# A change to a kernel

A Trainium2 kernel in raw Bass. Each change is traced through the code before it is run; then its result is given, and at the end why.

## The inputs

From the reference program:

~~~python
D_MODEL = 1024
BATCH = 1
SEQ = 1024
DEPTH = 1
CHUNK = 64
Q_BLOCK = 128
EPS = 1e-6
N_HEADS = 8
QK_NOPE = 64
QK_ROPE = 32
QK_HEAD = QK_NOPE + QK_ROPE
V_HEAD = 64
Q_LORA = 256
KV_LORA = 128
ROPE_THETA = 10000.0
ATTN_WIDTH = N_HEADS * V_HEAD
SSM_WIDTH = 256
SSM_GROUP = 16
SSM_GROUPS = SSM_WIDTH // SSM_GROUP
SSM_STATE = 64
DT_MIN = 1e-3
DT_MAX = 1e-1
CONV_WIDTH = 256
CONV_K = 31
MIX_WIDTH = ATTN_WIDTH + SSM_WIDTH + CONV_WIDTH
IN_SIZES = [Q_LORA, KV_LORA, QK_ROPE, SSM_WIDTH, CONV_WIDTH, CONV_WIDTH]
IN_PROJ = sum(IN_SIZES)
IN_SPLITS = [int(v) for v in np.cumsum(IN_SIZES)[:-1]]
N_EGROUPS = 4
EXP_PER_GROUP = 8
N_EXPERTS = N_EGROUPS * EXP_PER_GROUP
TOP_K = 2
D_FF_E = 512
MOE_BLOCK = 128
kernel_name = "hybrid_mla_s5_conformer_hmoe"
~~~

The reference program's inputs, by name, type and shape:

~~~text
x: float32 [1, 1024, 1024]
positions: int32 [1, 1024]
mix_norm: float32 [1, 1024]
w_in: float32 [1, 1024, 1184]
q_a_norm: float32 [1, 256]
w_uq: float32 [1, 256, 768]
kv_a_norm: float32 [1, 128]
w_ukv: float32 [1, 128, 1024]
q_norm: float32 [1, 96]
k_norm: float32 [1, 96]
ssm_lam_re: float32 [1, 16, 64]
ssm_lam_im: float32 [1, 16, 64]
ssm_b_re: float32 [1, 16, 64, 16]
ssm_b_im: float32 [1, 16, 64, 16]
ssm_c_re: float32 [1, 16, 16, 64]
ssm_c_im: float32 [1, 16, 16, 64]
ssm_d: float32 [1, 16, 16]
ssm_log_dt: float32 [1, 16]
ssm_w_glu: float32 [1, 256, 256]
conv_dw_w: float32 [1, 31, 256]
conv_dw_b: float32 [1, 256]
conv_ln_w: float32 [1, 256]
conv_ln_b: float32 [1, 256]
out_norm: float32 [1, 1024]
w_out: float32 [1, 1024, 1024]
ffn_norm: float32 [1, 1024]
w_grp: float32 [1, 1024, 4]
b_grp: float32 [1, 4]
w_exp: float32 [1, 1024, 32]
b_exp: float32 [1, 32]
w1: float32 [1, 32, 1024, 512]
w3: float32 [1, 32, 1024, 512]
w2: float32 [1, 32, 512, 1024]
~~~

## The kernel

This version passes the check below. Parts that the changes do not touch are left out, as marked.

~~~python
from contextlib import ExitStack
import numpy as np
import concourse.bass as bass
from concourse import mybir
ALU = mybir.AluOpType
ACT = mybir.ActivationFunctionType
F32 = mybir.dt.float32
F32R = mybir.dt.float32r
I32 = mybir.dt.int32
U32 = mybir.dt.uint32
AX = mybir.AxisListType.X
P = 128
# ... lines 13 to 23 left out
def build(nc, x, positions, mix_norm, w_in, q_a_norm, w_uq, kv_a_norm, w_ukv, q_norm, k_norm,
# ... lines 25 to 27 left out
    T, D = x.shape[1], x.shape[2]
    NT, KC = T // P, D // P
    QL, KL = q_a_norm.shape[1], kv_a_norm.shape[1]
    QH = q_norm.shape[1]
    H = w_uq.shape[2] // QH
    RD, ND = QH - QH // 3 * 2, QH // 3 * 2
    HR = RD // 2
    VD = w_ukv.shape[2] // H - ND
# ... lines 36 to 43 left out
    FF = w1.shape[3]
# ... lines 45 to 53 left out
    AW = H * VD
    with ExitStack() as ctx:
# ... lines 56 to 63 left out
        def at(off, *dims, parts=P):
            n = int(np.prod(dims))
            assert off + n <= WORDS
            v = arena[0:parts, off:off + n]
            if len(dims) == 2:
                return v.rearrange("p (a b) -> p a b", b=dims[1])
            if len(dims) == 3:
                return v.rearrange("p (a b c) -> p a b c", b=dims[1], c=dims[2])
            if len(dims) == 4:
                return v.rearrange("p (a b c d) -> p a b c d", b=dims[1], c=dims[2], d=dims[3])
            return v
        def own(name, off, a, b, dt):
            t_ = nc.alloc_sbuf_tensor_at(name, [P, a * b], dt, offset=base + 4 * off)
            return t_[:, :].rearrange("p (a b) -> p a b", b=b)
        hT = at(0, KC, NT, P)
        win = at(8192, KC, NIN)
        PADW = T + TAPS - 1
        upad = at(17664, 2, PADW)
# ... lines 82 to 88 stand in the diff
        utok = at(S0 + 4096, G, STEP, C)
        U = at(S0 + 6144, G, NJ)
        toep = at(S0 + 8192, G, P)
        WT = at(S0 + 10240, 2, NPAIR, P)
        CL = at(S0 + 12288, 2, NPAIR, STEP + 1, C)
        W = at(S0 + 14592, 2, NPAIR, STEP, C)
        cosj = at(S0 + 16640, NPAIR, NJ)
        sinj = at(S0 + 17664, NPAIR, NJ)
        decay = at(S0 + 18688, NPAIR, NJ)
        Bz = at(S0 + 19712, 2, NPAIR, 2, C)
        CTt = at(S0 + 20224, 2, NPAIR, C)
        C2 = at(S0 + 20480, 2, P)
        Bb = at(S0 + 20736, 2, NPAIR, C)
        Hk = at(YT0, NPAIR, STEP, C, parts=2 * C)
        Braw = at(YT0 + 1024, 2, NPAIR, C)
        kst = at(YT0 + 1280, NT, RD)
# ... lines 105 to 112 stand in the diff
        yssm = at(S0 + 16640, NT, SW)
        zT = at(S0 + 6144, 2, T)
# ... lines 115 to 126 stand in the diff
        rot_dve = at(14336 + 2816, 2, NT, RD)
        qT = [at(S0 + 1024 * b, T) for b in range(2)]
# ... lines 129 to 140 stand in the diff
        w13 = [[own(f"w{1 + 2 * k}_{b}", 12288 + 12288 * b + EW * k, KC, FF, F32) for k in range(2)] for b in range(2)]
        w2s = [own(f"w2_{b}", 12288 + 12288 * b + 2 * EW, FC, D, F32) for b in range(2)]
        M0 = 36864
        xg = [at(M0 + 1024 * b, D) for b in range(2)]
        ye = [at(M0 + 4096 + 1024 * b, D) for b in range(2)]
        he = at(M0 + 6144, FF)
        xgTh, xgTl = own("xgT_high", M0 + 2048, KC, P, F32R), own("xgT_rest", M0 + 3072, KC, P, F32R)
        heTh, heTl = own("heT_high", M0 + 7168, FC, P, F32R), own("heT_rest", M0 + 6656, FC, P, F32R)
        w13h = [own(f"w{1 + 2 * k}_high", EW * k, KC, FF, F32R) for k in range(2)]
        w13l = [[own(f"w{1 + 2 * k}_rest_{b}", 12288 + 12288 * b + EW * k, KC, FF, F32R) for k in range(2)] for b in range(2)]
        w2h = own("w2_high", 2 * EW, FC, D, F32R)
        w2l = [own(f"w2_rest_{b}", 12288 + 12288 * b + 2 * EW, FC, D, F32R) for b in range(2)]
# ... lines 153 to 175 left out
        ident = sb("ident", [P, P])
        ones = sb("ones", [P, P])
        minus_half = sb("minus_half", [P, NT * H])
        before = sb("before", [P, P])
# ... lines 180 to 187 left out
        normc = sb("normc", [P, 2 * KC + 4])
        wr = sb("wr", [P, KC, EG + NE])
        brow = sb("brow", [P, EG + NE])
        lg = rope.rearrange("p a i d -> p (a i d)")[:, 0:NT * (EG + NE)].rearrange("p (i e) -> p i e", i=NT)
        st = sb("st", [P, 128])
        qks = sb("qks", [P, 2, NT, H])
        halfpi = sb("halfpi", [P, 1])
        lamc, sc = at(YT0 + 1536, 3, NPAIR), at(YT0 + 1560, 20, NPAIR)
        Lp, Lv = at(YT0 + 1720, 2, STEP + 1, NPAIR), at(YT0 + 1864, 2, STEP, NPAIR)
# ... lines 197 to 203 left out
        tokf = sb("tokf", [P, NT])
        ovi = sb("ovi", [1, OVF + 2], I32)
        dmask = sb("dmask", [2 * C, C])
        bns = sb("bns", [P, NT, 8])
# ... lines 208 to 213 stand in the diff
        out_d = out.rearrange("a t d -> (a t) d")
        w1_e = w1[0].rearrange("e (p c) f -> e p c f", p=P)
        w3_e = w3[0].rearrange("e (p c) f -> e p c f", p=P)
        w2_e = w2[0].rearrange("e (p c) d -> e p c d", p=P)
        def sems(text):
            return [sem(n) for n in text.split()]
        consts_made, ssm_par_in, small_par_in, row_par_in = sems("consts_made ssm_par_in small_par_in row_par_in")
        win_ag_in, win_rest_in, x01_in, x23_in, x45_in, x67_in = sems("win_ag_in win_rest_in x01_in x23_in x45_in x67_in")
        x_squared, x_rms, x_normed, win_scaled, win_ag_scaled, mix_norm_in, wproj_in = sems("x_squared x_rms x_normed win_scaled win_ag_scaled mix_norm_in wproj_in")
        wproj_scaled, lo_filled, lo_drained, hi_filled = sems("wproj_scaled lo_filled lo_drained hi_filled")
        hi_drained, trig_ready, trig_done, phase_ready = sems("hi_drained trig_ready trig_done phase_ready")
        tables_made, ssm_w_ready, ssm_c_ready, hk_saved = sems("tables_made ssm_w_ready ssm_c_ready hk_saved")
        toep_in, kst_out, kpe_in, upad_ready, ssm_x_ready = sems("toep_in kst_out kpe_in upad_ready ssm_x_ready")
        lat_squared, lat_rms, qk_saved, qk_squared = sems("lat_squared lat_rms qk_saved qk_squared")
# ... lines 228 to 237 stand in the diff
        expe_in, expe_done, picks_ready, ranks_filled = sems("expe_in expe_done picks_ready ranks_filled")
        slots_ready, tab_filled, tab_ready, ov_slots = sems("slots_ready tab_filled tab_ready ov_slots")
        ov_filled, ov_tab_ready = sems("ov_filled ov_tab_ready")
        ov_table, w1_a_in, w1_b_in, w3_a_in, w3_b_in = sems("ov_table w1_a_in w1_b_in w3_a_in w3_b_in")
        w2_a_in, w2_b_in = sems("w2_a_in w2_b_in")
        idxg_copied, idxs_copied, rows_a_in, rows_b_in = sems("idxg_copied idxs_copied rows_a_in rows_b_in")
        xgT_filled, xgT_saved, a_filled, silu_e, b_filled = sems("xgT_filled xgT_saved a_filled silu_e b_filled")
        he_ready, heT_filled, heT_saved, y_filled = sems("he_ready heT_filled heT_saved y_filled")
        y_saved_a, y_saved_v, y_a_out, y_b_out = sems("y_saved_a y_saved_v y_a_out y_b_out")
        ov_w1_a_in, ov_w1_b_in, ov_w3_a_in, ov_w3_b_in = sems("ov_w1_a_in ov_w1_b_in ov_w3_a_in ov_w3_b_in")
        out_stored = sem("out_stored")
        pool_seq, act_seq, dve_seq, pool_steps, head_seq = sems("pool_seq act_seq dve_seq pool_steps head_seq")
        w2h_ready, w2_split, heTh_saved, xgTh_saved = sems("w2h_ready w2_split heTh_saved xgTh_saved")
        w1h_ready, w3h_ready, w1_split, w3_split = sems("w1h_ready w3h_ready w1_split w3_split")
        W13H_READY, W13_SPLIT = (w1h_ready, w3h_ready), (w1_split, w3_split)
        conv_done, qk_mean, qk_root, heads_made = sems("conv_done qk_mean qk_root heads_made")
        X_IN = (x01_in, x23_in, x45_in, x67_in)
        W13_IN, W2_IN = ((w1_a_in, w3_a_in), (w1_b_in, w3_b_in)), (w2_a_in, w2_b_in)
        FILLED = (a_filled, b_filled)
        ROWS_IN, Y_OUT = (rows_a_in, rows_b_in), (y_a_out, y_b_out)
        ov_w2_a_in, ov_w2_b_in = sems("ov_w2_a_in ov_w2_b_in")
# ... lines 259 to 269 left out
        fills_of = [i // 4 + 1 for i in tile_of]
        first_fill = [sum(fills_of[:n]) for n in range(STEPS + 1)]
        FILLS = first_fill[STEPS]
# ... lines 273 to 278 stand in the diff
        def make_heads_part(eng, link, settle, hd, b, a, rot):
            mult, buf = ALU.mult, (qn, kn)[a][b]
            r = qks[:, a, :, bass.ds(hd, 1)]
            if settle:
                settle()
            if a == 0:
                link(eng.tensor_tensor(buf, qraw[:, :, bass.ds(hd * QH, QH)], r.to_broadcast([P, NT, QH]), mult))
            else:
                link(eng.tensor_tensor(buf[:, :, 0:ND], kraw[:, :, bass.ds(hd * ND, ND)], r.to_broadcast([P, NT, ND]), mult))
                if settle:
                    settle()
                link(eng.tensor_tensor(buf[:, :, ND:QH], kpe, r.to_broadcast([P, NT, RD]), mult))
            link(eng.tensor_tensor(buf, buf, qkw[:, a, :].unsqueeze(1).to_broadcast([P, NT, QH]), mult))
            link(eng.tensor_tensor(rot[:, 0], buf[:, :, ND:QH], rope[:, 0], mult))
            link(eng.tensor_tensor(rot[:, 1, :, 0:HR], buf[:, :, ND + HR:QH], rope[:, 1, :, 0:HR], mult))
            link(eng.tensor_tensor(rot[:, 1, :, HR:RD], buf[:, :, ND:ND + HR], rope[:, 1, :, HR:RD], mult))
            link(eng.tensor_tensor(buf[:, :, ND:QH], rot[:, 0], rot[:, 1], ALU.add))
        @block.sync
        def _(sp):
            def load_x(k):
                sp.dma_start(xin[k], x_s[:, 2 * k:2 * k + 2, :]).then_inc(X_IN[k], 16)
            load_x(0)
            with nc.allow_non_contiguous_dma(reason="parameters of a few KiB"):
                sp.dma_start(normc[:, 0:KC], mix_norm[0].rearrange("(c p) -> p c", p=P)).then_inc(mix_norm_in, 16)
# ... lines 303 to 306 left out
            with nc.allow_non_contiguous_dma(reason="parameters of a few KiB"):
                for k, lam in enumerate((lam_re, lam_im)):
                    sp.dma_start(lamc[:, k, :], lam[0].rearrange("(r h) s -> (h s) r", h=2)).then_inc(ssm_par_in, 16)
                for h in range(2):
                    sp.dma_start(lamc[h * S:(h + 1) * S, 2, :],
                                   log_dt[0, h:G:2].partition_broadcast(S)).then_inc(ssm_par_in, 16)
# ... lines 313 to 319 left out
            with nc.allow_non_contiguous_dma(reason="parameters of a few KiB"):
                for k, (v, n) in enumerate(((out_norm, KC), (q_a_norm, 2), (kv_a_norm, 1))):
                    o = (KC, 2 * KC, 2 * KC + 2)[k]
                    sp.dma_start(normc[:, o:o + n], v[0].rearrange("(c p) -> p c", p=P)).then_inc(small_par_in, 16)
# ... lines 324 to 330 left out
            sp.dma_start(wukv, w_ukv[0]).then_inc(wproj_in, 16)
# ... lines 332 to 337 left out
                                 ).then_inc(toep_in, 16)
            sp.wait_ge(lo_drained, F_U(NT - 1) + 1)
            sp.dma_start(kpe_d.rearrange("(p i) d -> p i d", i=NT), kst).then_inc(kst_out, 16)
# ... lines 341 to 355 stand in the diff
            for b in range(2):
                sp.wait_ge(H2_OUT[b], 8 * NT)
            sp.wait_ge(lg_filled, NT)
# ... lines 359 to 364 left out
            def next_up(b, e):
                sp.wait_ge(a_filled, e + 1)
                sp.dma_start(w13[b][0], w1_e[e + 2]).then_inc(W13_IN[b][0], 16)
                sp.wait_ge(b_filled, e + 1)
                sp.dma_start(w13[b][1], w3_e[e + 2]).then_inc(W13_IN[b][1], 16)
# ... lines 370 to 373 left out
            with sp.Fori(0, NE // 2 - 2) as it:
# ... lines 375 to 382 left out
            with sp.Fori(0, OVF // 2) as it:
                for b in range(2):
                    with sp.If(n_ov > 2 * it + b):
                        e = sp.value_load(ovi[0:1, bass.ds(2 * it + b, 1)], min_val=0, max_val=NE - 1)
                        sp.wait_ge(b_filled, 2 * it + (NE - 1 + b))
                        sp.dma_start(w13[b][0], w1_e[e]).then_inc(OV_W13_IN[b][0], 16)
                        sp.dma_start(w13[b][1], w3_e[e]).then_inc(OV_W13_IN[b][1], 16)
# ... lines 390 to 392 left out
        def _(pool):
            seq = [0]
            def link(ins):
                seq[0] += 1
                ins.then_inc(pool_seq, 1)
                pool.wait_ge(pool_seq, seq[0])
# ... lines 399 to 422 left out
            pool.tensor_tensor(dmask[:, :], ident[0:2 * C, 0:C], ident[0:2 * C, C:2 * C], ALU.add).then_inc(consts_made, 1)
# ... lines 424 to 427 left out
            with nc.allow_non_contiguous_dma(reason="parameters of a few KiB"):
                for k, v in enumerate((ln_w, ln_b)):
                    pool.dma_start(lnwb[:, k, :], v[0].partition_broadcast(P)).then_inc(row_par_in, 16)
                for k, v in enumerate((q_norm, k_norm)):
                    pool.dma_start(qkw[:, k, :], v[0].partition_broadcast(P)).then_inc(row_par_in, 16)
                pool.dma_start(wr[:, :, 0:EG], w_grp[0].rearrange("(p c) n -> p c n", p=P)).then_inc(row_par_in, 16)
                pool.dma_start(wr[:, :, EG:EG + NE], w_exp[0].rearrange("(p c) n -> p c n", p=P)).then_inc(row_par_in, 16)
                pool.dma_start(brow[:, 0:EG], b_grp[0].partition_broadcast(P)).then_inc(row_par_in, 16)
                pool.dma_start(brow[:, EG:EG + NE], b_exp[0].partition_broadcast(P)).then_inc(row_par_in, 16)
            for half in range(2):
                for m in range(2):
                    pool.wait_ge(lo_drained, F_AG(half, 2 * m + 1) + 1)
                    v = natural(upad[:, m, TAPS - 1:PADW], half)
                    pool.tensor_tensor(v, v, natural(sigT[:, m, :], half), ALU.mult).then_inc(upad_ready, 1)
# ... lines 442 to 444 left out
            pool.tensor_scalar(wukv, wukv, normc[:, 2 * KC + 2:2 * KC + 3], None, ALU.mult).then_inc(wproj_scaled, 1)
# ... lines 446 to 448 left out
            def square_qk(i):
# ... lines 450 to 455 left out
                pool.tensor_tensor(sqk[i % 2], kv, kv, ALU.mult).then_inc(qk_squared, 1)
# ... lines 457 to 459 left out
            link(pool.tensor_scalar(st[:, 112:112 + NT], bns[:, :, 7], 1.0, LN_EPS, ALU.mult, ALU.add))
            pool.tensor_tensor(st[:, 112:112 + NT], st[:, 112:112 + NT], minus_half[:, 0:NT], ALU.pow).then_inc(ln_rstd, 1)
# ... lines 462 to 469 left out
            pool.wait_ge(heads_made, 2)
            with pool.Fori(1, H // 2) as it:
                pool.wait_ge(qkT_made, 2 * it)
                for b in range(2):
# ... lines 474 to 476 left out
                        ins.then_inc(head_seq, 1)
                        pool.wait_ge(head_seq, (it - 1) * (2 * LINKS) + n[0])
                    for a in range(2):
# ... lines 480 to 489 stand in the diff
                pool.wait_ge(x2_squared, i + 1)
                rms(96 + i, 104 + i, D, 1, EPS, x2_rms)
            pool.wait_ge(out_filled, NT)
# ... lines 493 to 497 left out
            def gather(b, e):
# ... lines 499 to 501 left out
                pool.indirect_dma_start(out=xg[b], out_offset=None, in_=h2_d,
                                        in_offset=bass.IndirectOffsetOnAxis(ap=idx[:, b, 0:1], axis=0),
                                        bounds_check=T - 1, oob_is_err=False).then_inc(ROWS_IN[b], 16)
# ... lines 505 to 561 left out
        def _(act):
            seq = [0]
            def link(ins):
                seq[0] += 1
                ins.then_inc(act_seq, 1)
                act.wait_ge(act_seq, seq[0])
            def lo(n):
                return psum[:, n % 4, :]
            def save_xT(i):
                for k in range(2):
                    act.wait_ge(lo_filled, F_XT(i, k) + 1)
                    act.activation(hT[:, 4 * k:4 * k + 4, i, :], lo(F_XT(i, k)).rearrange("p (c j) -> p c j", c=4),
                                   ACT.Copy).then_inc(lo_drained, 1)
            def square_x(i):
# ... lines 576 to 579 left out
                act.activation(tmp, xin[i // 2][:, i % 2, :], ACT.Square, accum_out=st[:, i:i + 1]).then_inc(x_squared, 1)
            def scale_x(i):
                act.wait_ge(x_rms, i + 1)
                act.activation(xin[i // 2][:, i % 2, :], xin[i // 2][:, i % 2, :], ACT.Copy, scale=st[:, 8 + i:9 + i]).then_inc(x_normed, 1)
            def save_ag(half):
                for m in range(2):
# ... lines 586 to 590 left out
                    act.activation(natural(upad[:, m, TAPS - 1:PADW], half), lo(n + 1).rearrange("p (i j) -> p i j", i=4),
                                   ACT.Copy).then_inc(lo_drained, 1)
# ... lines 593 to 605 left out
            act.activation(cosj, cosj, ACT.Sin, scale=-TWO_PI_SAFE, bias=halfpi[:, 0:1]).then_inc(tables_made, 1)
            act.wait_ge(rope_ang, 1)
            for k in range(2):
                act.activation(rope[:, k, :, HR:RD], rope[:, k, :, 0:HR], ACT.Sin,
                               **(dict(scale=-1.0, bias=halfpi[:, 0:1]) if k == 0 else {})).then_inc(rope_made, 1)
# ... lines 611 to 620 left out
            for i in range(NT):
# ... lines 622 to 624 left out
                act.activation(utok[:, :, i, :], lo(n)[:, RD:RD + SW].rearrange("p (g c) -> p g c", c=C),
                               ACT.Copy).then_inc(lo_drained, 1)
# ... lines 627 to 636 left out
            for half in range(2):
                for m in range(3):
# ... lines 639 to 641 left out
                    act.activation(natural(dst, half), lo(n).rearrange("p (i j) -> p i j", i=4), ACT.Copy).then_inc(lo_drained, 1)
# ... lines 643 to 647 left out
            act.activation(st[:, 16:16 + 2 * NT], lo(F_SSQ)[:, 0:2 * NT], ACT.Copy).then_inc(lo_drained, 1)
            act.wait_ge(lat_rms, 2)
            def save_qkv(i):
                for k in range(2):
                    n = F_QKV(i, k)
                    act.wait_ge(lo_filled, n + 1)
                    act.activation(qraw[:, i, k * 384:k * 384 + 384], lo(n)[:, 0:384], ACT.Copy,
                                   scale=st[:, 32 + i:33 + i]).then_inc(lo_drained, 1)
# ... lines 656 to 692 left out
            act.activation(at(14336 + 2816, 2 * NT * H), qks.rearrange("p a i h -> p (a i h)"), ACT.Sqrt).then_inc(qk_root, 1)
# ... lines 694 to 700 left out
            for i in range(NT):
                last = act.activation(ctok[:, i, :], ctok[:, i, :], ACT.Copy, scale=st[:, 72 + i:73 + i])
# ... lines 703 to 705 left out
            for i in range(NT):
                link(act.activation(tmp[:, 0:SW], sout[:, i, :], ACT.Square, accum_out=st[:, 48 + i:49 + i]))
            act.sem_inc(mid_squared, 1)
            def save_yT(r, c0):
                act.wait_ge(hi_filled, r + 1)
                for k in range(4):
                    last = act.activation(yT[:, c0:c0 + 2].rearrange("p c (k i) j -> p k i c j", k=4)[:, k],
                                          psum[:, 4 + k, :].rearrange("p (i c j) -> p i c j", i=2, c=2), ACT.Copy)
# ... lines 714 to 716 left out
            for i in range(NT):
                last = act.activation(sout[:, i, :], sout[:, i, :], ACT.Copy, scale=st[:, 56 + i:57 + i])
            link(last)
            act.sem_inc(mid_scaled, 1)
# ... lines 721 to 727 stand in the diff
                    act.wait_ge(qkT_made, 2 * it + (b + 1))
                    last = act.activation(kT[b][0:QH, :].rearrange("p (k n) -> p k n", k=2), psum[0:QH, 4 * b + 2:4 * b + 4, :], ACT.Copy)
                    last.then_inc(kT_saved, 1)
                def exponentials(n):
# ... lines 732 to 736 left out
                    act.activation(prob[n % 2][:, 0:L], psum[:, 2 * (n % 2):2 * (n % 2) + 2, :].rearrange("p a n -> p (a n)")[:, 0:L],
                                   ACT.Exp, bias=a[:, 0:1], accum_out=a[:, 1:2]).then_inc(p_ready, 1)
# ... lines 739 to 742 left out
                for n in range(STEPS):
                    for f in range(first_fill[n], first_fill[n + 1]):
                        if not by_dve[f]:
                            act.wait_ge(pT_filled, itF + (f + 1))
                            w = min(4, tile_of[n] + 1 - 4 * (f - first_fill[n]))
                            if f >= 4:
                                act.wait_ge(pv_done, itF + (f - 3))
                            act.activation(probT[f % 4][:, 0:w, :], psum[:, 4 + f % 2, 0:w * P].rearrange("p (a n) -> p a n", n=P),
# ... lines 751 to 769 stand in the diff
                act.activation(expg[:, i0:i1], expg[:, i0:i1], ACT.Exp).then_inc(expg_done, 1)
                act.wait_ge(expe_in, part + 1)
                act.activation(expe[:, i0:i1], expe[:, i0:i1], ACT.Exp).then_inc(expe_done, 1)
            for i in range(NT):
                act.wait_ge(x2_ready, i + 1)
                link(act.activation(junk, x2[:, i, :], ACT.Square, accum_out=st[:, 96 + i:97 + i]))
                act.sem_inc(x2_squared, 1)
                act.wait_ge(h2T_filled, i + 1)
                act.activation(h2T.rearrange("p (k c) n -> p k (c n)", k=2), psum[:, 4:6, :], ACT.Copy).then_inc(h2T_saved, 1)
# ... lines 779 to 781 left out
            def high_xgT(e):
                act.wait_ge(xgT_filled, e + 1)
                act.activation(xgTh.rearrange("p c n -> p (c n)"), psum[:, 3:5, :].rearrange("p k n -> p (k n)"),
                               ACT.Copy).then_inc(xgTh_saved, 1)
# ... lines 786 to 790 left out
            def high_heT(e):
                act.wait_ge(heT_filled, e + 1)
                act.activation(heTh.rearrange("p c n -> p (c n)"), psum[:, 2, :], ACT.Copy).then_inc(heTh_saved, 1)
            def save_y(b, e):
                act.wait_ge(idxs_copied, e + 1)
                act.wait_ge(y_filled, e + 1)
                act.activation(ye[b][:, 0:512], psum[:, 5, :], ACT.Copy, scale=idx[:, 2 + b, 1:2].bitcast(F32)).then_inc(y_saved_a, 1)
            def high_w13(k, b, e, h, arrived, n):
# ... lines 799 to 803 left out
                act.activation(w13h[k][:, c, :], w13[b][k][:, c, :], ACT.Copy).then_inc(W13H_READY[k], 1)
            def high_w2(b, e, h, arrived, n):
# ... lines 806 to 810 left out
                act.activation(w2h[:, c, :], w2s[b][:, c, :], ACT.Copy).then_inc(w2h_ready, 1)
            act.wait_ge(out_stored, 16 * NT)
            act.wait_ge(out_filled, NT)
# ... lines 814 to 863 left out
        def _(dve):
            seq = [0]
            def link(ins):
                seq[0] += 1
                ins.then_inc(dve_seq, 1)
                dve.wait_ge(dve_seq, seq[0])
# ... lines 870 to 877 left out
            M_, A_, S_ = ALU.mult, ALU.add, ALU.subtract
            def scale_w_in(arrived, c0, c1, done):
# ... lines 880 to 882 left out
                last.then_inc(done, 1)
# ... lines 884 to 1103 left out
            link(dve.reduce_sum(st[:, 120:120 + NT], kp2, AX))
            tt(qks[:, 1], qks[:, 1], st[:, 120:120 + NT].unsqueeze(2).to_broadcast([P, NT, H]), A_)
            dve.sem_inc(qk_summed, 1)
            qk_f, qkr = qks.rearrange("p a i h -> p (a i h)"), at(14336 + 2816, 2 * NT * H)
            ts(qk_f, qk_f, 1.0 / QH, EPS, M_, A_)
# ... lines 1109 to 1116 left out
            for b in range(2):
                for a in range(2):
                    make_heads_part(dve, link, None, b, b, a, rot_dve)
                    if (b, a) == (0, 0):
                        dve.wait_ge(sigm_done, 1)
                        tt(sout, sout, yssm, M_)
# ... lines 1123 to 1129 stand in the diff
                    dve.tensor_copy(qT[b][0:QH, :].rearrange("p (k n) -> p k n", k=2),
                                    psum[0:QH, 4 * b:4 * b + 2, :]).then_inc(qT_saved, 1)
                def row_max(n):
                    i = tile_of[n]
# ... lines 1134 to 1138 left out
                def save_o(n):
# ... lines 1140 to 1144 left out
                    dve.tensor_scalar(otok[:, tile_of[n], bass.ds((2 * it + n // NT) * VD, VD)],
                                      psum[:, 6 + n % 2, 0:VD], a[:, 2:3], None, M_).then_inc(o_saved, 1)
# ... lines 1147 to 1150 left out
                for n in range(STEPS):
# ... lines 1152 to 1156 left out
                                dve.wait_ge(pv_done, itF + (f - 3))
                            dve.tensor_copy(probT[f % 4][:, 0:w, :], psum[:, 4 + f % 2, 0:w * P].rearrange("p (a n) -> p a n", n=P)
                                            ).then_inc(pT_saved_v, 1)
                    if n + 2 < STEPS:
# ... lines 1161 to 1168 stand in the diff
            def choose(part):
                i0, i1 = ROUTE[part]
                n_t = i1 - i0
                gl, el = lg[:, i0:i1, 0:EG], lg[:, i0:i1, EG:EG + NE].rearrange("p t (g k) -> p t g k", g=EG)
# ... lines 1173 to 1176 left out
                def first_max(hot, top, x_, n_):
                    link(dve.reduce_max(top, x_, AX))
                    tt(hot, x_, over(top, n_), ALU.is_equal)
# ... lines 1180 to 1184 left out
                tt(eg, gl, over(gmx, EG), S_)
# ... lines 1186 to 1203 left out
                dve.wait_ge(expg_done, part + 1)
                link(dve.reduce_sum(t_, eg, AX))
                dve.wait_ge(expe_done, part + 1)
# ... lines 1207 to 1210 left out
            def place(part):
# ... lines 1212 to 1217 left out
                dve.wait_ge(ranks_filled, part + 1)
                tt(wk, pk, psum[:, 2 * part, 0:n_t * NE].rearrange("p (t e) -> p t e", e=NE).unsqueeze(1).to_broadcast(every), M_)
                link(dve.reduce_sum(order, wk, AX))
                ts(bk, order, 63.5, 1.0 / P, S_, M_)
                ts(bk, bk, ROUND, None, A_)
                ts(bk, bk, ROUND, None, S_)
# ... lines 1224 to 1233 left out
                v_ = psum[:, bank, 0:2 * (c1 - c0)].rearrange("p (v b) -> p v b", v=2)
                ts(tabi[:, c0:c1, 0], v_[:, 0, :], SKIP_ROW, None, A_)
                link(dve.tensor_copy(tabf[:, c0:c1, 1], v_[:, 1, :]))
            ts(tokf[:, :], toki[:, :], -SKIP_ROW, None, A_)
# ... lines 1238 to 1244 stand in the diff
                if i >= 2:
                    dve.wait_ge(H2_OUT[i % 2], 16 * (i // 2))
                    dve.wait_ge(h2T_filled, i - 1)
                qc = "p (q c) -> p q c"
                dve.scalar_tensor_tensor(h2[i % 2].rearrange("p (c q) -> p q c", c=KC), x2[:, i, :].rearrange(qc, c=KC),
                                         st[:, 104 + i:105 + i], fnorm.rearrange(qc, c=KC), M_, M_).then_inc(h2_ready, 1)
# ... lines 1251 to 1258 left out
            ts(nov, nov, ROUND + 1.0, 0.0, S_, ALU.max)
# ... lines 1260 to 1262 left out
            def rest_heT(e):
                dve.wait_ge(heTh_saved, e + 1)
                dve.tensor_tensor(heTl.rearrange("p c n -> p (c n)"), psum[:, 2, :],
                                  heTh.rearrange("p c n -> p (c n)").bitcast(F32), S_).then_inc(heT_saved, 1)
            def rest_xgT(e):
                dve.wait_ge(xgTh_saved, e + 1)
                dve.tensor_tensor(xgTl.rearrange("p c n -> p (c n)"), psum[:, 3:5, :].rearrange("p k n -> p (k n)"),
                                  xgTh.rearrange("p c n -> p (c n)").bitcast(F32), S_).then_inc(xgT_saved, 1)
            def rest_w13(k, b, e):
                for h in range(2):
                    c = slice(h * KC // 2, (h + 1) * KC // 2)
                    dve.wait_ge(W13H_READY[k], 2 * e + (h + 1))
                    dve.tensor_tensor(w13l[b][k][:, c, :], w13[b][k][:, c, :], w13h[k][:, c, :].bitcast(F32),
                                      S_).then_inc(W13_SPLIT[k], 1)
            def rest_w2(b, e):
                for h in range(2):
                    c = slice(h * FC // 2, (h + 1) * FC // 2)
                    dve.wait_ge(w2h_ready, 2 * e + (h + 1))
                    dve.tensor_tensor(w2l[b][:, c, :], w2s[b][:, c, :], w2h[:, c, :].bitcast(F32), S_).then_inc(w2_split, 1)
# ... lines 1282 to 1287 left out
            def save_y(b, e):
                dve.wait_ge(idxs_copied, e + 1)
                dve.wait_ge(y_filled, e + 1)
                dve.tensor_scalar(ye[b][:, 512:D], psum[:, 6, :], idx[:, 2 + b, 1:2].bitcast(F32), None, M_).then_inc(y_saved_v, 1)
# ... lines 1292 to 1355 left out
        def _(pe):
# ... lines 1357 to 1481 left out
            with pe.Fori(0, H // 2) as it:
                it16, itF = pe.snap(STEPS * it), pe.snap(FILLS * it)
                ita, itv = pe.snap(saved_a[FILLS] * it), pe.snap(saved_v[FILLS] * it)
                for b in range(2):
                    pe.wait_ge(heads_made, 2 * it + (b + 1))
# ... lines 1487 to 1489 left out
                    last.then_inc(qkT_made, 1)
                def scores(n):
                    b, i = n // NT, tile_of[n]
                    if n % NT == 0:
                        pe.wait_ge(qT_saved, 2 * it + (b + 1))
                        pe.wait_ge(kT_saved, 2 * it + (b + 1))
# ... lines 1496 to 1507 left out
                def turn_probs(n):
                    pe.wait_ge(p_ready, it16 + (n + 1))
                    for f in range(first_fill[n], first_fill[n + 1]):
                        if f < 2:
                            pe.wait_ge(qT_saved, 2 * it + 2)
# ... lines 1513 to 1515 left out
                        for j in range(j0, min(j0 + 4, tile_of[n] + 1)):
                            last = pe.transpose(psum[:, 4 + f % 2, (j - j0) * P:(j - j0 + 1) * P], prob[n % 2][:, j * P:(j + 1) * P], ident[:, :])
                        last.then_inc(pT_filled, 1)
                def values(n):
                    i = tile_of[n]
                    if n < 2:
                        pe.wait_ge(kT_saved, 2 * it + 2)
                    else:
                        pe.wait_ge(o_saved, it16 + (n - 1))
                    for f in range(first_fill[n], first_fill[n + 1]):
                        saved(f, n)
                        j0 = 4 * (f - first_fill[n])
                        for j in range(j0, min(j0 + 4, i + 1)):
                            last = pe.matmul(psum[:, 6 + n % 2, 0:VD], probT[f % 4][:, j - j0, :],
                                             vtok[:, j, bass.ds((2 * it + n // NT) * VD, VD)], start=(j == 0), stop=(j == i))
# ... lines 1531 to 1533 left out
                for n in range(STEPS):
                    turn_probs(n)
                    if n + 2 < STEPS:
                        scores(n + 2)
                    if n >= 1:
# ... lines 1539 to 1553 stand in the diff
                    pe.wait_ge(lg_saved, i - 1)
                for c in range(KC):
                    last = pe.matmul(psum[:, 6 + i % 2, 0:EG + NE], h2T[:, c, :], wr[:, c, :], start=(c == 0), stop=(c == KC - 1))
                last.then_inc(lg_filled, 1)
            def ranks(part):
                i0, i1 = ROUTE[part]
                pe.wait_ge(picks_ready, part + 1)
                o = psum[:, 2 * part, 0:(i1 - i0) * NE]
                pe.matmul(o, before[:, :], both[:, i0:i1].rearrange("p t e -> p (t e)"), start=True, stop=False)
                last = pe.matmul(o, ones[:, :], prior[:, i0:i1].rearrange("p t e -> p (t e)"), start=False, stop=True)
                if part == 1:
                    last = pe.matmul(psum[:, 3, 0:NE], ones[:, :], prior[:, NT, :], start=True, stop=True)
                last.then_inc(ranks_filled, 1)
            def table(part):
                i0, i1 = ROUTE[part]
                pe.wait_ge(slots_ready, part + 1)
# ... lines 1570 to 1574 left out
            def overflow_table():
                pe.wait_ge(ov_slots, 1)
                for i in range(NT):
                    for k in range(2):
# ... lines 1579 to 1602 stand in the diff
                if i >= 1:
                    logits(i - 1)
            turn_h2(NT - 1)
            logits(NT - 1)
# ... lines 1607 to 1609 left out
            def turn_rows(b, e, gathers):
                pe.wait_ge(ROWS_IN[b], gathers)
                for c in range(KC):
                    last = pe.transpose(psum[:, 3 + c // 4, (c % 4) * P:(c % 4 + 1) * P], xg[b][:, c * P:(c + 1) * P], ident[:, :])
                last.then_inc(xgT_filled, 1)
            def up(k, b, e):
                parts = ((xgTh, w13h[k]), (xgTl, w13h[k]), (xgTh, w13l[b][k]))
                for c in range(KC):
                    if c % (KC // 2) == 0:
                        pe.wait_ge(W13_SPLIT[k], 2 * e + (1 + 2 * c // KC))
                    for n, (x_, w_) in enumerate(parts):
                        last = pe.matmul(psum[:, k, :], x_[:, c, :], w_[:, c, :], start=(c == 0 and n == 0), stop=(c == KC - 1 and n == 2))
# ... lines 1622 to 1627 left out
            def down(b, e):
# ... lines 1629 to 1632 left out
                parts = ((heTh, w2h), (heTl, w2h), (heTh, w2l[b]))
# ... lines 1634 to 1696 left out
~~~

## The check

Each version is built for the chip and then run in the instruction-level simulator with its race detector on. The run must end, and the outputs must be finite and agree with the reference within bounds. A version can fail by a data race, a semaphore race, a deadlock, NaN or inf, wrong values, a read of memory that it has not written, or a refusal by the build. The simulator fills memory that was never written with NaN and refuses most reads of bytes that still belong to an earlier tile.

## Change 1, to the kernel above

~~~diff
--- before.py
+++ after.py
@@ -82,7 +82,7 @@
         cqT = at(19772, 2, T)
         ckvT = at(21820, T)
         kpe = at(22844, NT, RD)
-        S0, YT0 = 23100, 44092
+        S0, YT0 = 23104, 44096
         xin = [at((S0, S0 + 2048, S0 + 4096, YT0 + 2048)[k], 2, D) for k in range(4)]
         wuq = at(S0 + 2048, 2, H * QH)
         wglu = at(S0 + 3584, 2, SW)
@@ -105,8 +105,8 @@
         sigT = at(19772, 2, T)
         sqc = at(14336, 3, T)
         cacc = at(YT0 + 2048, 2, T)
-        wukv = at(48188, H * (ND + VD))
-        tmp = at(49212, 1024)
+        wukv = at(48192, H * (ND + VD))
+        tmp = at(49216, 1024)
         Vrot = at(S0 + 4096, 2, NPAIR, NJ)
         Zs = at(S0 + 10240, 2, NPAIR, NJ)
         Xp = at(S0 + 4096, 2, NPAIR, NJ)
@@ -115,12 +115,13 @@
         sout = at(S0 + 8192, NT, SW)
         cperm = at(S0 + 14592, 2, NT, P)
         ctok = at(S0, NT, CW)
-        yT = at(YT0, 4, NT, P)
+        yTr = own("yT_raw", YT0, 4, NT * P, F32)
+        yT = yTr.rearrange("p c (i j) -> p c i j", j=P)
         qraw = at(0, NT, H * QH)
         kraw = at(6144, NT, H * ND)
         vtok = at(10240, NT, H * VD)
         qn = [at(14336 + 768 * b, NT, QH) for b in range(2)]
-        kn = [at(14336 + 1536, NT, QH), at(S0 + 12032, NT, QH)]
+        kn = [at(14336 + 1536, NT, QH), at(48192, NT, QH)]
         sqq = [at(14336 + 1280 * b, H, QH) for b in range(2)]
         sqk = [at(14336 + 1280 * b + 768, H, ND) for b in range(2)]
         rot = at(14336 + 2304, 2, NT, RD)
@@ -129,12 +130,16 @@
         kT = [at(S0 + 2048 + 1024 * b, T) for b in range(2)]
         prob = [at(S0 + 4096 + 1024 * b, T) for b in range(2)]
         probT = [at((S0 + 6144, S0 + 6656, S0 + 7168, 17664)[b], 4, P) for b in range(4)]
-        otok = at(S0 + 7936, NT, AW)
-        wout = at(35900, KC, D)
-        oT = at(0, 4, NT, P)
+        otok = at(31648, NT, AW)
+        OC = AW // P
+        wYr, wOr = own("wout_y_raw", 35904 + OC * D, 4, D, F32), own("wout_o_raw", 35904, OC, D, F32)
+        yTh, yTl = own("yT_high", 0, 4, NT * P, F32R), own("yT_rest", YT0, 4, NT * P, F32R)
+        wYh, wYl = own("wout_y_high", 18432, 4, D, F32R), own("wout_y_rest", 35904 + OC * D, 4, D, F32R)
+        wOh, wOl = own("wout_o_high", 12288, OC, D, F32R), own("wout_o_rest", 35904, OC, D, F32R)
+        oTh, oTl = own("oT_high", 23456, OC, NT * P, F32R), own("oT_rest", 27552, OC, NT * P, F32R)
         x2 = at(4096, NT, D)
-        h2 = [at(32768, D), at(49212, D)]
-        junk = at(48188, D)
+        h2 = [at(32768, D), at(49216, D)]
+        junk = at(48192, D)
         h2T = at(33792, KC, P)
         fnorm = at(34816, D)
         EW = KC * FF
@@ -208,6 +213,7 @@
         psum = ctx.enter_context(nc.psum_tensor("psum", [P, 8, 512], F32))
         kpe_d = nc.dram_tensor("kpe_scratch", [T, RD], F32).ap()
         h2_d = nc.dram_tensor("h2_scratch", [T, D], F32).ap()
+        orms_d = nc.dram_tensor("orms_scratch", [T, 1], F32).ap()
         x_s = x.rearrange("a (p i) d -> (a p) i d", i=NT)
         out_s = out.rearrange("a (p i) d -> (a p) i d", i=NT)
         h2_s = h2_d.rearrange("(p i) d -> p i d", i=NT)
@@ -228,10 +234,13 @@
         qk_summed, rope_ang, rope_made, ln_stats, ln_rstd = sems("qk_summed rope_ang rope_made ln_stats ln_rstd")
         ln_done, z_ready, sigm_done, glu_done, mid_squared = sems("ln_done z_ready sigm_done glu_done mid_squared")
         mid_rms, mid_scaled, mid_done, wout_in = sems("mid_rms mid_scaled mid_done wout_in")
-        wout_scaled, qkT_made, qT_saved, kT_saved = sems("wout_scaled qkT_made qT_saved kT_saved")
+        y_part_high, y_part_split, wo_high, wo_split = sems("y_part_high y_part_split wo_high wo_split")
+        oT_high, y_out_filled, y_out_saved, orms_out, orms_in = sems("oT_high y_out_filled y_out_saved orms_out orms_in")
+        x_tail, fnorm_in = sems("x_tail fnorm_in")
+        qkT_made, qT_saved, kT_saved = sems("qkT_made qT_saved kT_saved")
         s_filled, s_masked, s_max, p_ready, pT_filled = sems("s_filled s_masked s_max p_ready pT_filled")
         pT_saved_a, pT_saved_v, pv_done, sum_inv, o_saved = sems("pT_saved_a pT_saved_v pv_done sum_inv o_saved")
-        o_squared, o_rms, o_scaled, oT_filled, oT_saved = sems("o_squared o_rms o_scaled oT_filled oT_saved")
+        o_squared, o_rms, oT_filled, oT_saved = sems("o_squared o_rms oT_filled oT_saved")
         x_again, out_filled, x2_ready, x2_squared, x2_rms = sems("x_again out_filled x2_ready x2_squared x2_rms")
         h2_ready, h2_a_stored, h2_b_stored, h2T_filled = sems("h2_ready h2_a_stored h2_b_stored h2T_filled")
         h2T_saved, lg_filled, lg_saved, expg_in, expg_done = sems("h2T_saved lg_filled lg_saved expg_in expg_done")
@@ -273,6 +282,8 @@
         by_dve = [f % 3 == 2 for f in range(FILLS)]
         saved_a = [sum(not v for v in by_dve[:f]) for f in range(FILLS + 1)]
         saved_v = [sum(by_dve[:f]) for f in range(FILLS + 1)]
+        Y_PIECE_AT = {1: 0, 2: 1, 4: 2, 6: 3, 8: 4, 10: 5, 11: 6, 12: 7}
+        PIECES = len(Y_PIECE_AT)
         block = ctx.enter_context(nc.Block())
         def natural(view, half):
             return view.rearrange("p (j i) -> p i j", i=NT)[:, half * 4:half * 4 + 4, :]
@@ -341,15 +352,28 @@
             sp.wait_ge(kst_out, 16)
             sp.dma_start(kpe, kpe_d.rearrange("(i p) d -> p i d", p=P)).then_inc(kpe_in, 16)
             sp.wait_ge(mid_done, 1)
-            sp.dma_start(wout, w_out[0].rearrange("(c p) n -> p c n", p=P)).then_inc(wout_in, 16)
+            w_out_c = w_out[0].rearrange("(c p) n -> p c n", p=P)
+            sp.dma_start(wYr, w_out_c[:, OC:KC, :]).then_inc(wout_in, 16)
+            sp.dma_start(wOr, w_out_c[:, 0:OC, :]).then_inc(wout_in, 16)
+            sp.wait_ge(heads_made, H)
+            sp.dma_start(x2[:, 0:NT - 2, :], x_s[:, 0:NT - 2, :]).then_inc(x_again, 16)
             sp.wait_ge(o_saved, H * NT)
-            sp.dma_start(x2, x_s).then_inc(x_again, 16)
+            sp.dma_start(x2[:, NT - 2:NT, :], x_s[:, NT - 2:NT, :]).then_inc(x_tail, 16)
+            sp.wait_ge(o_rms, 1)
+            with nc.allow_non_contiguous_dma(reason="one word per token"):
+                sp.dma_start(orms_d.rearrange("(i p) a -> p (i a)", p=P), st[:, 88:88 + NT]).then_inc(orms_out, 16)
+            sp.wait_ge(orms_out, 16)
+            sp.dma_start(st[:, 120:120 + NT], orms_d.rearrange("(p i) a -> p (i a)", i=NT)).then_inc(orms_in, 16)
             sp.wait_ge(oT_filled, NT)
-            sp.dma_start(fnorm, ffn_norm[0].partition_broadcast(P)).then_inc(x_again, 16)
-            for b in range(2):
-                sp.dma_start(w13[b][0], w1_e[b]).then_inc(W13_IN[b][0], 16)
-                sp.dma_start(w13[b][1], w3_e[b]).then_inc(W13_IN[b][1], 16)
-            for i in range(NT):
+            sp.dma_start(fnorm, ffn_norm[0].partition_broadcast(P)).then_inc(fnorm_in, 16)
+            sp.wait_ge(y_out_filled, NT)
+            sp.dma_start(w13[0][1], w3_e[0]).then_inc(W13_IN[0][1], 16)
+            for i in range(NT):
+                if i == NT - 1:
+                    sp.wait_ge(out_filled, NT)
+                    sp.dma_start(w13[0][0], w1_e[0]).then_inc(W13_IN[0][0], 16)
+                    sp.dma_start(w13[1][0], w1_e[1]).then_inc(W13_IN[1][0], 16)
+                    sp.dma_start(w13[1][1], w3_e[1]).then_inc(W13_IN[1][1], 16)
                 sp.wait_ge(h2_ready, i + 1)
                 sp.dma_start(h2_s[:, i, :], h2[i % 2]).then_inc(H2_OUT[i % 2], 16)
                 sp.dma_start(out_s[:, i, :], x2[:, i, :]).then_inc(out_stored, 16)
@@ -480,10 +504,6 @@
                         make_heads_part(pool, hlink, settle, 2 * it + b, b, a, rot)
                     assert n[0] == (b + 1) * LINKS
                     pool.sem_inc(heads_made, 1)
-            pool.wait_ge(wout_in, 16)
-            for c in range(KC):
-                last = pool.tensor_scalar(wout[:, c, :], wout[:, c, :], normc[:, KC + c:KC + c + 1], None, ALU.mult)
-            last.then_inc(wout_scaled, 1)
             pool.wait_ge(o_squared, NT)
             rms(80, 88, AW, NT, EPS, o_rms)
             for i in range(NT):
@@ -721,7 +741,18 @@
             save_yT(R_SOUT, 0)
             act.wait_ge(hi_drained, R_SOUT + 1)
             act.sem_inc(mid_done, 1)
-            with act.Fori(0, H // 2) as it:
+            def high_y_piece(k):
+                c = k % 4
+                if k < 4:
+                    if k == 0:
+                        act.wait_ge(wout_in, 32)
+                    act.activation(wYh[:, c, :], wYr[:, c, :], ACT.Copy,
+                                   scale=normc[:, KC + OC + c:KC + OC + c + 1]).then_inc(y_part_high, 1)
+                else:
+                    if k == 4:
+                        act.wait_ge(heads_made, H)
+                    act.activation(yTh[:, c, :], yTr[:, c, :], ACT.Copy).then_inc(y_part_high, 1)
+            def attend(it, last_pair):
                 it16, itF = act.snap(STEPS * it), act.snap(FILLS * it)
                 ita, itv = act.snap(saved_a[FILLS] * it), act.snap(saved_v[FILLS] * it)
                 def save_kT(b):
@@ -751,19 +782,24 @@
                                            ACT.Copy).then_inc(pT_saved_a, 1)
                     if n + 2 < STEPS:
                         exponentials(n + 2)
+                    if last_pair and n in Y_PIECE_AT:
+                        high_y_piece(Y_PIECE_AT[n])
+            with act.Fori(0, H // 2 - 1) as it:
+                attend(it, False)
+            with act.Fori(H // 2 - 1, H // 2) as it:
+                attend(it, True)
             act.wait_ge(o_saved, H * NT)
             for i in range(NT):
-                link(act.activation(prob[0][:, 0:AW], otok[:, i, :], ACT.Square, accum_out=st[:, 80 + i:81 + i]))
+                link(act.activation(tmp[:, 0:AW], otok[:, i, :], ACT.Square, accum_out=st[:, 80 + i:81 + i]))
             act.sem_inc(o_squared, NT)
-            act.wait_ge(o_rms, 1)
-            for i in range(NT):
-                act.activation(otok[:, i, :], otok[:, i, :], ACT.Copy, scale=st[:, 88 + i:89 + i]).then_inc(o_scaled, 1)
             for i in range(NT):
                 act.wait_ge(oT_filled, i + 1)
-                for c in range(4):
-                    last = act.activation(oT[:, c, :, 16 * i:16 * i + 16].rearrange("p i j -> p j i"),
-                                          psum[:, i % 4, c * P:(c + 1) * P].rearrange("p (j i) -> p j i", i=NT), ACT.Copy)
-                last.then_inc(oT_saved, 1)
+                for c in range(OC):
+                    last = act.activation(oTh[:, c].rearrange("p (i j) -> p j i", i=NT)[:, 16 * i:16 * i + 16, :],
+                                          psum[:, 4 + i % 4, c * P:(c + 1) * P].rearrange("p (j i) -> p j i", i=NT), ACT.Copy)
+                last.then_inc(oT_high, 1)
+                if i < OC:
+                    act.activation(wOh[:, i, :], wOr[:, i, :], ACT.Copy, scale=normc[:, KC + i:KC + i + 1]).then_inc(wo_high, 1)
             def gate_exponentials(part):
                 i0, i1 = ROUTE[part]
                 act.wait_ge(expg_in, part + 1)
@@ -1123,7 +1159,16 @@
                         dve.sem_inc(glu_done, 1)
                 dve.sem_inc(heads_made, 1)
             dve.wait_ge(mid_done, 1)
-            with dve.Fori(0, H // 2) as it:
+            def rest_y_piece(k):
+                c = k % 4
+                dve.wait_ge(y_part_high, k + 1)
+                if k < 4:
+                    dve.scalar_tensor_tensor(wYl[:, c, :], wYr[:, c, :], normc[:, KC + OC + c:KC + OC + c + 1],
+                                             wYh[:, c, :].bitcast(F32), M_, S_).then_inc(y_part_split, 1)
+                else:
+                    dve.tensor_tensor(yTl[:, c, :], yTr[:, c, :], yTh[:, c, :].bitcast(F32),
+                                      S_).then_inc(y_part_split, 1)
+            def attend(it, last_pair):
                 it16, itF = dve.snap(STEPS * it), dve.snap(FILLS * it)
                 def save_qT(b):
                     dve.wait_ge(qkT_made, 2 * it + (b + 1))
@@ -1161,8 +1206,35 @@
                         row_max(n + 2)
                     if n >= 1:
                         save_o(n - 1)
+                    if last_pair and n - 1 in Y_PIECE_AT:
+                        rest_y_piece(Y_PIECE_AT[n - 1])
                 save_o(STEPS - 1)
-            dve.wait_ge(x_again, 16 * 2)
+            with dve.Fori(0, H // 2 - 1) as it:
+                attend(it, False)
+            with dve.Fori(H // 2 - 1, H // 2) as it:
+                attend(it, True)
+            def out_bank(i):
+                return psum[:, 2 * (i % 2):2 * (i % 2) + 2, :]
+            dve.wait_ge(x_again, 16)
+            for i in range(NT):
+                if i == NT - 2:
+                    dve.wait_ge(x_tail, 16)
+                dve.wait_ge(y_out_filled, i + 1)
+                xi = x2[:, i, :].rearrange("p (a n) -> p a n", a=2)
+                dve.tensor_tensor(xi, xi, out_bank(i), A_).then_inc(y_out_saved, 1)
+                dve.wait_ge(oT_high, i + 1)
+                for c in range(OC):
+                    part = oTh[:, c].rearrange("p (i j) -> p j i", i=NT)[:, 16 * i:16 * i + 16, :]
+                    last = dve.tensor_tensor(oTl[:, c].rearrange("p (i j) -> p j i", i=NT)[:, 16 * i:16 * i + 16, :],
+                                             psum[:, 4 + i % 4, c * P:(c + 1) * P].rearrange("p (j i) -> p j i", i=NT),
+                                             part.bitcast(F32), S_)
+                last.then_inc(oT_saved, 1)
+                if i < OC:
+                    dve.wait_ge(wo_high, i + 1)
+                    dve.scalar_tensor_tensor(wOl[:, i, :], wOr[:, i, :], normc[:, KC + i:KC + i + 1],
+                                             wOh[:, i, :].bitcast(F32), M_, S_).then_inc(wo_split, 1)
+            dve.wait_ge(orms_in, 16)
+            dve.wait_ge(fnorm_in, 16)
             def save_logits(i):
                 dve.wait_ge(lg_filled, i + 1)
                 dve.tensor_tensor(lg[:, i, :], psum[:, 6 + i % 2, 0:EG + NE], brow[:, :], A_).then_inc(lg_saved, 1)
@@ -1238,7 +1310,9 @@
             for i in range(NT):
                 dve.wait_ge(out_filled, i + 1)
                 xi = x2[:, i, :].rearrange("p (a n) -> p a n", a=2)
-                dve.tensor_tensor(xi, xi, psum[:, 2 * (i % 2):2 * (i % 2) + 2, :], A_).then_inc(x2_ready, 1)
+                if i == 0:
+                    dve.wait_ge(y_out_saved, NT)
+                dve.scalar_tensor_tensor(xi, out_bank(i), st[:, 120 + i:121 + i], xi, M_, A_).then_inc(x2_ready, 1)
                 if i >= 1:
                     save_logits(i - 1)
                 dve.wait_ge(x2_rms, i + 1)
@@ -1539,15 +1613,37 @@
                         values(n - 1)
                 values(STEPS - 1)
                 pe.wait_ge(o_saved, it16 + STEPS)
-            for i in range(NT):
-                pe.wait_ge(o_scaled, i + 1)
+            def turn_o(i):
                 if i >= 4:
                     pe.wait_ge(oT_saved, i - 3)
-                for c in range(4):
-                    last = pe.transpose(psum[:, i % 4, c * P:(c + 1) * P], otok[:, i, c * P:(c + 1) * P], ident[:, :])
+                for c in range(OC):
+                    last = pe.transpose(psum[:, 4 + i % 4, c * P:(c + 1) * P], otok[:, i, c * P:(c + 1) * P], ident[:, :])
                 last.then_inc(oT_filled, 1)
+            def turn_h2(i):
+                pe.wait_ge(h2_ready, i + 1)
+                if i >= 1:
+                    pe.wait_ge(h2T_saved, i)
+                for c in range(KC):
+                    last = pe.transpose(psum[:, 4 + c // 4, (c % 4) * P:(c % 4 + 1) * P], h2[i % 2][:, c * P:(c + 1) * P], ident[:, :])
+                last.then_inc(h2T_filled, 1)
+            def project_out(i, x_parts, w_parts, done):
+                parts = ((x_parts[0], w_parts[0]), (x_parts[1], w_parts[0]), (x_parts[0], w_parts[1]))
+                for k in range(2):
+                    for c in range(OC):
+                        for n, (x_, w_) in enumerate(parts):
+                            last = pe.matmul(psum[:, 2 * (i % 2) + k, :], x_[:, c, i * P:(i + 1) * P], w_[:, c, 512 * k:512 * (k + 1)],
+                                             start=(c == 0 and n == 0), stop=(c == OC - 1 and n == 2))
+                    if k == 0 and done is out_filled and i >= 1:
+                        turn_h2(i - 1)
+                last.then_inc(done, 1)
+            pe.wait_ge(y_part_split, PIECES)
+            for i in range(NT):
+                if i >= 2:
+                    pe.wait_ge(y_out_saved, i - 1)
+                project_out(i, (yTh, yTl), (wYh, wYl), y_out_filled)
+                turn_o(i)
             pe.wait_ge(oT_saved, NT)
-            pe.wait_ge(wout_scaled, 1)
+            pe.wait_ge(wo_split, OC)
             def logits(i):
                 pe.wait_ge(h2T_saved, i + 1)
                 if i >= 2:
@@ -1579,24 +1675,12 @@
                         last = pe.matmul(psum[:, 7, 0:2 * OVF], rowhot[:, k, i, :], ovval[:, k, i].rearrange("p v o -> p (v o)"),
                                          start=(i == 0 and k == 0), stop=(i == NT - 1 and k == 1))
                 last.then_inc(ov_filled, 1)
-            def turn_h2(i):
-                pe.wait_ge(h2_ready, i + 1)
-                if i >= 1:
-                    pe.wait_ge(h2T_saved, i)
-                for c in range(KC):
-                    last = pe.transpose(psum[:, 4 + c // 4, (c % 4) * P:(c % 4 + 1) * P], h2[i % 2][:, c * P:(c + 1) * P], ident[:, :])
-                last.then_inc(h2T_filled, 1)
-            for i in range(NT):
-                if i >= 2:
+            for i in range(NT):
+                if i < 2:
+                    pe.wait_ge(y_out_saved, NT - 1 + i)
+                else:
                     pe.wait_ge(x2_ready, i - 1)
-                for k in range(2):
-                    for c in range(KC):
-                        y_ = oT[:, c, i, :] if c < 4 else yT[:, c - 4, i, :]
-                        last = pe.matmul(psum[:, 2 * (i % 2) + k, :], y_, wout[:, c, 512 * k:512 * (k + 1)],
-                                         start=(c == 0), stop=(c == KC - 1))
-                    if i >= 1 and k == 0:
-                        turn_h2(i - 1)
-                last.then_inc(out_filled, 1)
+                project_out(i, (oTh, oTl), (wOh, wOl), out_filled)
                 if i == NT - 1:
                     pe.wait_ge(x2_ready, NT - 1)
                     ranks(0)
~~~

### Trace

1. Hunks in order.
- `S0, YT0`, `wukv`, `tmp` move up 4 words (23104, 44096, 48192, 49216).
- `yT` becomes a view of the new tensor `yT_raw`.
- `kn[1]` moves to 48192.
- `otok` moves to 31648. `wout` and `oT` are replaced by raw, high and rest tensors. `h2[1]` and `junk` shift by 4.
- New DRAM `orms_d`, new semaphores, `Y_PIECE_AT` with `PIECES` = 8.
- Sync: split `w_out` load, split `x2` load, `orms` round trip, reordered `w13` loads.
- Pool: `wout` scaling removed.
- Act: `high_y_piece`, loop split, scaling of `otok` removed, `oTh` from banks 4..7, `wOh`.
- DVE: `rest_y_piece`, y-sum loop, `oTl`, `wOl`, scaled final add.
- PE: `turn_o`, `project_out` run twice.

2. Word ranges, with T=1024, NT=8, KC=8, H=8, AW=512, OC=4, QH=96.
- `wOr/wOl` 35904..40000, `wYr/wYl` 40000..44096, `yTr/yTl` 44096..48192.
- `kn[1]` 48192..48960, `tmp` 49216..50240.
- `yTh` 0..4096, `x2` 4096..12288, `wOh` 12288..16384, `wYh` 18432..22528.
- `oTh` 23456..27552, `oTl` 27552..31648, `otok` 31648..35744.
- Attention: `qT` 23104..25152, `kT` ..27200, `prob` ..29248, `probT[0..2]` ..30784, `probT[3]` 17664..18176.
These tile without overlap among tensors live together. The top grows 4 words; `WORDS` is left out.

3. Writes over older data during attention.
- Does `wYh` hit live bytes? It covers the tail of `upad`, `cqT` and part of `ckvT`; `kpe` starts at 22844 and `probT[3]` ends at 18176. It is written in the last pair, after `mid_done` and after q/k/v exist.
- `yTh` covers `qraw` 0..4096. `act.wait_ge(heads_made, H)` at k == 4 follows Pool's last `make_heads_part`.
- The early `x2[:, 0:6]` load covers 4096..10240, which is the `qraw` tail and `kraw`, behind `sp.wait_ge(heads_made, H)`. `vtok` at 10240..14336 is hit only by tiles 6 and 7, behind `o_saved` 64.
- `kn[1]` takes the bytes of `wukv`. DVE first writes it after `qks` is final, which depends on the kv matmuls that read `wukv`.
- `otok` at S0+8544 onward covers part of `sout`. DVE writes it after `dve.wait_ge(mid_done, 1)`, the same guard the old S0+7936 placement relied on for `sout` at S0+8192.

4. Piece counts. STEPS = 16 (`n // NT` is b, `o_saved` totals 64 over 4 trips). Act emits pieces at n = 1,2,4,6,8,10,11,12, so `y_part_high` reaches 8. DVE runs them at n = 2,3,5,7,9,11,12,13, each waiting k+1, so `y_part_split` reaches 8 = `PIECES`. `wout_in` is waited at 32, the full count of both DMAs. Can piece 4 deadlock on `heads_made` 8? Pool's last trip it=3 waits `qkT_made` 6, and act's `save_kT` in pair 3 already implies 8. The wait is already met.

5. In-place rest writes. `wYl` over `wYr`, `yTl` over `yTr` and `wOl` over `wOr` each follow act's read through `y_part_high` or `wo_high`. Act's `wOr` read follows `wout_in` 32 on its own queue. `wOh` covers the `vtok` tail, `qn` and most of `kn[0]`, and is written after `act.wait_ge(o_saved, H * NT)`. `oTh` and `oTl` cover `qT/kT/prob/probT` and are written after `oT_filled`, which PE posts after `pe.wait_ge(o_saved, it16 + STEPS)`. The square's junk output moved to `tmp` and stays clear of them.

6. Names. `save_yT` writes through `yT`, now a view of `yT_raw`, and both act and DVE read `yTr`, so writer and reader share a name. `yTh, wYh, oTh, wOh` are written by act and the four rest tensors by DVE, each fully (c = 0..3, i = 0..7) before PE's waits on `y_part_split` 8, `oT_saved` 8 and `wo_split` 4. Other uses of `yT` in omitted lines are not printed.

7. PSUM, y phase.
- Banks 0..3: trip i=2 reuses banks 0,1 behind `y_out_saved` 1; i=7 waits 6.
- Banks 4..7: `turn_o(4)` waits `oT_saved` 1; `turn_o(7)` waits 4.
- Do act and DVE meet in one bank? DVE reads bank 4+i%4 only after `oT_high` i+1, attached to act's last read, and act has then moved to the next bank. The Trainium skill, "PSUM — Partial Sum Buffer", states ScalarE and VectorE queues are strict FIFO.
- Cycle? DVE trip i needs `y_out_filled` i+1 and `oT_high` i+1; PE posts both in trip i, needing only DVE trips i-2 and i-4. No cycle forms.
- Each DVE op has at most one PSUM tensor input.

8. PSUM, o phase. Trip 0 waits `y_out_saved` 7 (tile 6, banks 0,1) and trip 1 waits 8 (banks 2,3). `turn_h2` on banks 4,5 and `logits` on 6,7 follow `pe.wait_ge(oT_saved, NT)`. DVE's read-after-write on `x2` is closed by `dve.wait_ge(y_out_saved, NT)`. `h2[0]`, `h2T` and `fnorm` lie inside `otok`: `fnorm` waits `oT_filled` 8; act's squares precede `o_rms`, waited earlier on sync. `h2[1]` on `tmp` follows `orms_in`.

9. Values. Partition p of `otok` tile i is token i·128+p. `orms_d` stores it at index `(i p)` and it is read back as `(p i)`, so `st[p, 120+i]` is token p·8+i, matching `x_s`. `oTh` column i'·128+16i+j receives token i·128+8j+i' = 8(16i+j)+i', also matching. The rms factor is per output row, so applying it only to the attention product after the matmul is equivalent. `w_out` chunks 0..3 pair with `normc[KC+i]` and chunks 4..7 with `normc[KC+OC+c]`, as in the removed Pool loop. `st[:,120:128]` was last read by DVE before `heads_made`. The three-term split drops only low×low. The strided store is inside `allow_non_contiguous_dma`; the read-back has 8 contiguous words per partition.

10. `w13` loads, EW = 4096.
- `w13[0][1]` 16384..20480 overlaps `wYh` and `probT[3]`. `sp.wait_ge(y_out_filled, NT)` follows PE's last `wYh` read. DVE's `wYh` reads precede `y_part_split`.
- `w13[0][0]` covers `wOh`; `w13[1][0]` at 24576 and `w13[1][1]` up to 32768 cover `oTh`, `oTl` and the `otok` head. All three wait `out_filled` 8.
- Deadlock? `out_filled` 8 needs `turn_h2(6)`, hence `h2_ready` 7, which needs `H2_OUT[0]` 48 from tiles 0, 2 and 4. Sync issued those before the i == 7 wait.
- Do the w13 highs at 0..8192 hit `yTh` or `x2` too early? Act waits `out_stored` and `out_filled` before them.

11. Removed waits. `wout_scaled` and `o_scaled` lose producer and waiter together in the printed lines. PE's read of `otok` now rests on `o_saved` 64 at the loop end. `x_again`, `x_tail` and `fnorm_in` each carry one DMA and are waited at 16.

12. Legality. F32R outputs from act `Copy` and DVE subtraction, and 512-column F32R matmuls, use 4-byte elements, one bank each, with `start` only on the first of twelve. New forms are `scalar_tensor_tensor` writing F32R, a single-trip `Fori(3, 4)` and strided F32R writes. On builder limits for these, and on register use from the doubled `snap` calls, the Trainium skill does not say.

13. Weighing. No printed access lacks an ordering, the counts agree, and the layouts match. The riskiest access is the early `x2[:, 0:NT-2]` load and the `yTh` write over `qraw/kraw`, closed by the waits on `heads_made` H. A build refusal of the new forms or a race in omitted lines remains possible. The forecast is that the version passes.

Verdict before the run: it passes the check (chance of passing: 66 in 100).

### Result

The version passed the check. It also gave the right result on a Trainium2 chip.

## Why change 1 passed

A near version read memory that it had not written, or went out of bounds:

~~~text
RuntimeError: Attempt to read data for sbuf tensor wout_y_raw_50 (id: 8) accessed memory that's potentially conflicting with
  - arena (line 57, 
~~~

From that version to this one:

~~~diff
--- before.py
+++ after.py
@@ -116,5 +116,6 @@
         cperm = at(S0 + 14592, 2, NT, P)
         ctok = at(S0, NT, CW)
-        yT = at(YT0, 4, NT, P)
+        yTr = own("yT_raw", YT0, 4, NT * P, F32)
+        yT = yTr.rearrange("p c (i j) -> p c i j", j=P)
         qraw = at(0, NT, H * QH)
         kraw = at(6144, NT, H * ND)
@@ -131,7 +132,5 @@
         probT = [at((S0 + 6144, S0 + 6656, S0 + 7168, 17664)[b], 4, P) for b in range(4)]
         otok = at(31648, NT, AW)
-        wout = at(35904, KC, D)
         OC = AW // P
-        yTr = own("yT_raw", YT0, 4, NT * P, F32)
         wYr, wOr = own("wout_y_raw", 35904 + OC * D, 4, D, F32), own("wout_o_raw", 35904, OC, D, F32)
         yTh, yTl = own("yT_high", 0, 4, NT * P, F32R), own("yT_rest", YT0, 4, NT * P, F32R)
@@ -354,5 +353,7 @@
             sp.dma_start(kpe, kpe_d.rearrange("(i p) d -> p i d", p=P)).then_inc(kpe_in, 16)
             sp.wait_ge(mid_done, 1)
-            sp.dma_start(wout, w_out[0].rearrange("(c p) n -> p c n", p=P)).then_inc(wout_in, 16)
+            w_out_c = w_out[0].rearrange("(c p) n -> p c n", p=P)
+            sp.dma_start(wYr, w_out_c[:, OC:KC, :]).then_inc(wout_in, 16)
+            sp.dma_start(wOr, w_out_c[:, 0:OC, :]).then_inc(wout_in, 16)
             sp.wait_ge(heads_made, H)
             sp.dma_start(x2[:, 0:NT - 2, :], x_s[:, 0:NT - 2, :]).then_inc(x_again, 16)
@@ -745,5 +746,5 @@
                 if k < 4:
                     if k == 0:
-                        act.wait_ge(wout_in, 16)
+                        act.wait_ge(wout_in, 32)
                     act.activation(wYh[:, c, :], wYr[:, c, :], ACT.Copy,
                                    scale=normc[:, KC + OC + c:KC + OC + c + 1]).then_inc(y_part_high, 1)
~~~

The weakest place is ownership by name. `own` allocates a separate tensor over bytes that `arena` also covers. The rule comes from the check and the message: the simulator refuses most reads of bytes that were last written under another tensor.

The near version loaded `w_out` through `wout = at(35904, KC, D)`, an `arena` view of words 35904..44096. It then read words 40000..44096 as `wYr`. The message names that pair, `wout_y_raw` against `arena`. The refused instruction is likely the first read, `act.activation(wYh[:, c, :], wYr[:, c, :], ...)`.

The passing version writes under the names it reads: `sp.dma_start(wYr, w_out_c[:, OC:KC, :])` and `sp.dma_start(wOr, w_out_c[:, 0:OC, :])`. Two DMAs now share `wout_in`, so `act.wait_ge(wout_in, 32)` waits for the full count. The Trainium skill, "DMA: Bandwidth & Descriptors", warns that a partial count on a shared semaphore can pass before either transfer has landed.

`yT = yTr.rearrange(...)` does the same for `save_yT`. Without it `yT_raw` would likely be refused next (not run).

The addresses are equal in both versions, so the refusal likely concerns the checker alone. The near version on a chip: not run.

The trace in hindsight. The forecast was right. Steps 4 and 6 reach two of the lines that differ: `wout_in` at 32, and writer and reader sharing `yT_raw`. No step checked the deciding one, the load written under `wYr`. Step 6 did not make that name check for `wYr` or `wOr`, and `wYr` is where the near version failed.

Step 7 is false in "PE posts both": PE posts `y_out_filled` and `oT_filled`, and act posts `oT_high`. No cycle follows. Step 8 is false in "lie inside `otok`" for `fnorm`: it spans 34816..35840 and `otok` ends at 35744, 96 words earlier. Two overlaps are stated too widely, with no effect on the ordering: in step 5 `oTh` and `oTl` leave out words 23104..23456 of `qT` and all of `probT[3]`, and in step 10 words 23456..24576 of `oTh` lie below `w13[1][0]`.

Resting on left-out lines: step 3 (`kn[1]` over `wukv`), step 4 (STEPS = 16, when `save_kT` runs), step 10 (the w13 highs). The result settles `WORDS` and step 12's builder doubts.

To carry over. When a change reads bytes through a new `own` tensor laid over `arena`, check for every such name, DMA-loaded ones included, that the last write before the first read uses that same tensor. If the load is split for this, raise the shared semaphore's wait to the full count.
